# A change to a kernel

A Trainium2 kernel in raw Bass. Each change is traced through the code before it is run; then its result is given, and at the end why.

## The inputs

From the reference program:

~~~python
D_MODEL = 1024
BATCH = 1
SEQ = 256
DEPTH = 1
D_MIX = D_MODEL
ATTN_HEAD_DIM = 64
ATTN_HEADS = (D_MIX // 2) // ATTN_HEAD_DIM
ATTN_WIDTH = ATTN_HEADS * ATTN_HEAD_DIM
DILATED_PATTERNS = ((128, 1), (512, 4), (2048, 16))
ALIBI_MAX_BIAS = 8.0
HGRN_KEY_DIM = 128
HGRN_VAL_DIM = 128
HGRN_HEADS = (D_MIX - ATTN_WIDTH) // HGRN_VAL_DIM
HGRN_WIDTH = HGRN_HEADS * HGRN_VAL_DIM
HGRN_FDIM = HGRN_HEADS * HGRN_KEY_DIM
HGRN_CHUNK = 64
IN_SPLITS = (ATTN_WIDTH, ATTN_WIDTH, ATTN_WIDTH, HGRN_FDIM, HGRN_FDIM, HGRN_FDIM, HGRN_WIDTH, HGRN_WIDTH)
D_IN = 3 * ATTN_WIDTH + 3 * HGRN_FDIM + 2 * HGRN_WIDTH
N_EXPERTS = 16
CAPACITY_FACTOR = 2
D_FF_EXPERT = D_MODEL
NORM_EPS = 1e-6
NEG_INF = -1e30
HEAD_DIM = 64
D_RWKV = D_MODEL // 2
RWKV_HEADS = D_RWKV // HEAD_DIM
DECAY_LORA = 64
ICL_LORA = 64
GATE_LORA = 128
RWKV_GN_EPS = 64e-5
D_MOBA = D_MODEL // 2
MOBA_HEADS = D_MOBA // HEAD_DIM
MOBA_BLOCK = 256
MOBA_TOPK = 3
MOBA_Q_CHUNK = 32
D_SSM = D_MODEL // 2
def setup_inputs(seed=0):
    out = dict(first_inputs(seed))
    for name, value in second_inputs(seed + 1).items():
        if name != "x":
            out[name + "_2"] = value
    return out
def setup_inputs(seed=0):
    import zlib
    import numpy as np
    out = dict(_drawn_inputs(seed))
    spreads = {}
    factors = {'attn_q_norm_w': 5.498,
     'attn_k_norm_w': 5.786,
     'hgrn_lb_fwd': 4.572,
     'hgrn_lb_bwd': 6.532,
     'hgrn_out_norm_w': 3.288,
     'norm2_w': 2.838,
     'rwkv_w2_2': 5.016,
     'rwkv_a0_2': 8.0,
     'rwkv_k_k_2': 37.032,
     'rwkv_k_a_2': 5.346,
     'rwkv_ln_w_2': 34.56,
     'rwkv_ln_b_2': 64.0,
     'ssm_a_re_2': 200.0,
     'ssm_glu_b_2': 58.331,
     'gate_b_2': 4.498,
     'router_group_b_2': 19.154,
     'router_expert_b_2': 17.732,
     'ln2_b_2': 2.735,
     'ssm_a_im_2': 53.736,
     'ssm_b_re_2': 57.872,
     'ssm_b_im_2': 64.0,
     'ssm_c_re_2': 64.0,
     'ssm_c_im_2': 64.0,
     'ssm_log_dt_2': 46.176}
    for name, (base, spread) in spreads.items():
        noise = np.random.default_rng([zlib.crc32(name.encode()), seed]).standard_normal(out[name].shape)
        drawn = base * np.exp(spread * noise) if base else spread * noise
        out[name] = jnp.asarray(drawn.astype(out[name].dtype))
    for name, factor in factors.items():
        out[name] = (out[name] * factor).astype(out[name].dtype)
    return out
~~~

## The kernel

This version passes the check below. Parts that the changes do not touch are left out, as marked.

~~~python
from contextlib import ExitStack
import numpy as np
import concourse.bass as bass
from concourse import mybir
F32 = mybir.dt.float32
ALU = mybir.AluOpType
ACT = mybir.ActivationFunctionType
AXX = mybir.AxisListType.X
P = 128
SEQ = 256
NT = SEQ // P
DM = 1024
KD = DM // P
# ... lines 14 to 18 left out
NG, EPG = 4, 8
NSLOT = 2 * SEQ
ROOM = 64
# ... lines 22 to 26 left out
RMS_EPS, LN_EPS, GN_EPS = 1e-6, 1e-5, 64e-5
# ... lines 28 to 66 left out
ROW_VECTORS = [("out_norm_w", 128), ("router_b", 36), ("mu", 1536), ("w0", HW), ("a0", HW), ("k_k", HW),
               ("k_a", HW), ("r_k", HW), ("gn_w", HW), ("gn_b", HW), ("ln1_w", DM), ("ln1_b", DM),
               ("ln2_w", DM), ("ln2_b", DM)]
SHARED = {
# ... lines 71 to 76 left out
    "pu_out0": ("n1_rows", 2), "ssm_bT": ("n1_T", 4), "ssm_rotated": ("p1_out0", 6),
# ... lines 78 to 105 left out
class Stage:
    def __init__(self, tensor=None, vector=None, scalar=None, gpsimd=None, sync=None, done=None, held=(),
                 mag=None, v=None, y=None, parts=None):
        self.parts = parts
        self.tensor, self.vector, self.scalar, self.gpsimd, self.sync = tensor, vector, scalar, gpsimd, sync
        self.done, self.held, self.mag, self.v, self.y = done, held, mag, v, y
def in_parts(tensor, vector, scalar, **other):
# ... lines 113 to 117 left out
    return Stage(tensor=whole(tensor), vector=whole(vector), scalar=whole(scalar),
# ... lines 119 to 133 left out
class Columns:
    def __init__(self, tensor, start, end):
        self.tensor, self.free_list, self.held, self.log = tensor, [(start, end)], {}, {}
    def take(self, name, n, top=False):
        order = list(enumerate(self.free_list))
        for j, (a, b) in reversed(order) if top else order:
            if b - a >= n:
                a = b - n if top else a
                self.free_list[j] = (self.free_list[j][0], a) if top else (a + n, b)
                self.held[name] = self.log[name] = (a, a + n)
                return self.tensor[:, a:a + n]
        raise MemoryError(f"{name} {n} {self.free_list} {self.held}")
    def release(self, *names):
        for name in names:
            self.free_list.append(self.held.pop(name))
        merged = []
        for a, b in sorted(self.free_list):
            if merged and merged[-1][1] == a:
                merged[-1] = (merged[-1][0], b)
            elif a < b:
                merged.append((a, b))
        self.free_list = merged
# ... lines 156 to 159 left out
def two_blocks(nc, D, const_at, stop=99):
    ctx = ExitStack()
    sems = {}
    def inc(name):
        while name in SHARED:
            name = SHARED[name][0]
        if name not in sems:
            sems[name] = ctx.enter_context(nc.semaphore(name))
        return sems[name]
    def count(name, n):
        base, first = 0, name
        while name in SHARED:
            base += SHARED[name][1]
            name = SHARED[name][0]
        return inc(first), n + base
    with ctx:
# ... lines 176 to 179 left out
        cols = Columns(arena, SLOTS * UNIT, TOTAL)
# ... lines 181 to 191 left out
        vec_sb = cols.take("vec", n_vec)
        vec, a = {}, 0
        for name, n in COLUMN_VECTORS:
            vec[name] = vec_sb[:, a:a + n]
# ... lines 196 to 216 left out
        ident = const("ident")
        begin = ctx.enter_context(nc.sbuf_tensor("begin", [1, E2 + 8], mybir.dt.int32))
        x_sb = cols.take("x", NT * DM).rearrange("p (t d) -> p t d", t=NT)
        def bank(b, n=512):
            return psum[:, b, 0:n]
        def banks(b, n):
            return psum[:, b:b + n, :].rearrange("p b n -> p (b n)")
        class Chain:
            def __init__(self, eng, name):
                self.eng, self.name, self.n = eng, name, 0
            def __call__(self, ins):
                self.n += 1
                ins.then_inc(inc(self.name), 1)
# ... lines 230 to 266 left out
        def load_unit(sp, u, unit):
            src, k, n = unit
# ... lines 269 to 271 left out
            sp.dma_start(slot(u, k, n), src).then_inc(inc(f"slot_loaded{slot_number(u)}"), 16)
        def load_inputs(sp):
            sp.dma_start(x_sb, D["x"].rearrange("(t p) d -> p t d", p=P)).then_inc(inc("x_loaded"), 16)
            sp.dma_start(const_sb[:, 0:STAYS], D["consts"][:, 0:STAYS]).then_inc(inc("first_loaded"), 16)
            sp.dma_start(vec_sb, D["vectors"][:, 0:n_vec]).then_inc(inc("first_loaded"), 16)
            load_unit(sp, 0, first_units[0])
            sp.dma_start(const_sb[:, STAYS:], D["consts"][:, STAYS:n_const]).then_inc(inc("const_loaded"), 16)
            sp.dma_start(rows_a, row_source("out_norm_w", "router_b")).then_inc(inc("const_loaded"), 16)
            sp.dma_start(w_router.rearrange("p (k e) -> p k e", k=KD), D["w_router"].rearrange("k p e -> p k e"))\
# ... lines 281 to 328 stand in the diff
                the_chain["v"] = Chain(dve, "vector_step")
            return the_chain["v"]
        def achain(act):
            if "a" not in the_chain:
                the_chain["a"] = Chain(act, "scalar_step")
# ... lines 334 to 338 left out
        def project(tag, lhs, ready, jobs, lanes=2, v_copy=None, a_copy=None, after=(), places=(0, 1, 2, 3), by_k=None):
            n_places = len(places)
            v_copy = v_copy or (lambda dve, out, src: dve.tensor_copy(out, src))
            a_copy = a_copy or (lambda act, out, src: act.activation(out, src, ACT.Copy))
            def tensor(pe):
                pe.wait_ge(*count(*ready))
                for sem, n in after:
                    pe.wait_ge(*count(sem, n))
                finished = 0
                for j, (u, kind, sub, n, kt, out) in enumerate(jobs):
                    w = slot(u, kt, n)
                    unit_ready(pe, u)
                    if j >= n_places:
                        pe.wait_ge(*count(f"{tag}_out{(j - n_places) % lanes}", (j - n_places) // lanes + 1))
                    b = bank(places[j % n_places])
                    blocks = [(b[:, 0:n], None)] if kind == "tok" else \
                        [(b[:, e * SEQ:(e + 1) * SEQ], (2 * sub + e) * P) for e in range(2)]
                    for o, c in blocks:
                        for k in range(kt):
                            if by_k and j == 0 and c == 0 and k % 2 == 0:
                                pe.wait_ge(*count(*by_k(k)))
                            if kind == "tok":
                                mm = pe.matmul(o, lhs[:, k, sub * P:(sub + 1) * P], w[:, k, :],
                                               start=(k == 0), stop=(k == kt - 1))
                            else:
                                mm = pe.matmul(o, w[:, k, c:c + P], lhs[:, k, :],
                                               start=(k == 0), stop=(k == kt - 1))
                            if finished:
                                mm.then_inc(inc("units_used"), 1)
                                finished = 0
                            if kind == "tok" and k == kt // 2 - 1 or kind == "T" and k == kt - 1 and c // P % 2 == 0:
                                yield
                    mm.then_inc(inc(tag + "_product"), 1)
                    finished = j + 1 == len(jobs) or jobs[j + 1][0] != u
                    if j + 1 < len(jobs):
                        yield
                pe.wait_ge(*count(tag + "_product", len(jobs)))
                pe.sem_inc(inc("units_used"), 1)
            def copies(eng, lane, copy):
                for j, (u, kind, sub, n, kt, out) in enumerate(jobs):
                    if j % lanes == lane:
                        eng.wait_ge(*count(tag + "_product", j + 1))
                        b = bank(places[j % n_places])
                        src = b[:, 0:n] if kind == "tok" else b.rearrange("p (e s) -> p e s", e=2)
                        copy(eng, out, src).then_inc(inc(f"{tag}_out{lane}"), 1)
                        yield
            return in_parts(tensor, lambda dve: copies(dve, 0, v_copy), lambda act: copies(act, 1, a_copy),
# ... lines 386 to 396 stand in the diff
        jobs = [(3 + u, "tok", t, 512, KD, qkv[:, t, 512 * u:512 * u + 512]) for u in range(3) for t in range(NT)]
        proj1 = project("p1", hT, ("n1_T", KD // 2), jobs, after=[("hg_sigmoids", 6)], places=(3,), **by_scalar)
        jobs = [(6 + u, "tok", t, 512, KD, ig[:, t, 512 * u:512 * u + 512]) for u in range(2) for t in range(NT)]
        proj2 = project("p2", hT, ("n1_T", KD // 2), jobs, after=[*proj1.done, ("hg_low", 1)], places=(3, 2), **by_scalar)
        def attention_by_pairs(tag, src, inputs_done, out, mask, norm, qkT=None, banks_free=(), out_banks=(7, 7), second_free=()):
            if qkT is None:
# ... lines 403 to 409 left out
            qk = src[:, :, 0:2 * HW]
            if norm:
                sq, ms, sd = second_half, tiny(32), tiny(32)
# ... lines 413 to 416 left out
            def prepare(dve):
                step = vchain(dve)
                dve.wait_ge(*count(tag + "_squares", NT))
                step(dve.tensor_reduce(ms, sq.rearrange("p (h d) -> p h d", d=HD), AXX, ALU.add))
                dve.tensor_scalar(ms, ms, 1.0 / HD, RMS_EPS, ALU.mult, ALU.add).then_inc(inc(tag + "_ms"), 1)
                yield
                dve.wait_ge(*count(tag + "_sd", 1))
                step(dve.reciprocal(sd, sd))
                for t in range(NT):
                    v = qk[:, t].rearrange("p (h d) -> p h d", d=HD)
                    last = dve.tensor_tensor(v, v, along(sd[:, 16 * t:16 * t + 16], HD, 2), ALU.mult)
                    last.then_inc(inc(tag + "_rows"), 1)
                yield
                for j in range(4):
                    dve.wait_ge(*count(tag + "_turned", j + 1))
                    o, i = qkT[:, 2 * j:2 * j + 2], bank(4 + j).rearrange("p (e s) -> p e s", e=2)
                    w = vec["q_w"] if j < 2 else vec["k_w"]
                    dve.tensor_scalar(o, i, w, HD ** -0.5 if j < 2 else 1.0, ALU.mult, ALU.mult)\
                       .then_inc(inc(tag + "_T"), 1)
                yield
            def gpsimd(pool):
                pool.wait_ge(*count("p1_out0", 4))
                for t in range(NT):
                    pool.tensor_tensor(sq.rearrange("p (t c) -> p t c", t=NT)[:, t], qk[:, t], qk[:, t], ALU.mult)\
                        .then_inc(inc(tag + "_squares"), 1)
            def tensor(pe):
                if norm:
                    pe.wait_ge(*count(tag + "_rows", NT))
# ... lines 445 to 447 left out
                for j in range(4):
                    for c in (2 * j, 2 * j + 1):
                        for t in range(NT):
                            mm = pe.transpose(bank(4 + j)[:, (c % 2) * SEQ + t * P:(c % 2) * SEQ + (t + 1) * P],
                                              src[:, t, c * P:(c + 1) * P], ident)
                    mm.then_inc(inc(tag + "_turned"), 1)
                yield
                pe.wait_ge(*count(tag + "_T", 4))
# ... lines 456 to 465 left out
                def turn(h):
# ... lines 467 to 471 left out
                    for t in range(NT):
                        for k in range(NT):
                            mm = pe.transpose(bank(turned_banks[h % 2])[:, k * SEQ + t * P:k * SEQ + (t + 1) * P],
                                              sc[h % 4][:, t, k * P:(k + 1) * P], ident)
                    mm.then_inc(inc(tag + "_probs_turned"), 1)
                def weigh(p):
# ... lines 478 to 480 left out
                    for k in range(NT):
                        for e in range(2):
                            h = 2 * p + e
                            mm = pe.matmul(weighed(p)[64 * e:64 * e + 64], src[:, k, 2 * HW + h * HD:2 * HW + (h + 1) * HD],
# ... lines 485 to 504 left out
            def softmax(dve):
                step = vchain(dve)
# ... lines 507 to 517 left out
                def divide(h):
                    dve.wait_ge(*count(tag + "_exp", h + 1))
                    step(dve.reciprocal(rden[:, 2 * h:2 * h + 2], den[:, 2 * h:2 * h + 2]))
# ... lines 521 to 553 left out
            def vector(dve):
                if norm:
                    yield from prepare(dve)
                yield from softmax(dve)
            def exps(act):
                if norm:
                    act.wait_ge(*count(tag + "_ms", 1))
                    act.activation(sd, ms, ACT.Sqrt).then_inc(inc(tag + "_sd"), 1)
                else:
                    for j in range(4):
                        act.wait_ge(*count(tag + "_turned", j + 1))
                        act.activation(qkT[:, 2 * j:2 * j + 2], bank(4 + j).rearrange("p (e s) -> p e s", e=2), ACT.Copy,
                                       scale=HD ** -0.5 if j < 2 else 1.0).then_inc(inc(tag + "_T"), 1)
# ... lines 567 to 573 left out
                def exp(h):
                    act.wait_ge(*count(tag + "_max", h + 1))
                    for t in range(NT):
                        ins = act.activation(sc[h % 4][:, t], sc[h % 4][:, t], ACT.Exp, bias=nmax[:, 2 * h + t:2 * h + t + 1],
                                             accum_out=den[:, 2 * h + t:2 * h + t + 1])
                    ins.then_inc(inc(tag + "_exp"), 1)
# ... lines 580 to 600 left out
            if not norm:
                cols.release(tag + "qkT", tag + "odd", tag + "even")
# ... lines 603 to 606 left out
        def hgrn():
# ... lines 608 to 623 left out
            ms, sd = tiny(8), tiny(8)
            lbv = vec["lb"].rearrange("p (d r k) -> p d r k", d=2, r=2)
# ... lines 626 to 634 left out
                    dims.append([2 * n, size // (2 * n)])
                dims.append([n + 1024, 2])
                if n > 1:
                    dims.append([1, n])
                return bass.AP(tensor=ap2.tensor, offset=ap2.offset + t0, ap=dims)
# ... lines 640 to 646 stand in the diff
                        pe.wait_ge(*count("hg_raw_used", j - 3))
# ... lines 648 to 653 stand in the diff
                                mm.then_inc(inc("units_used"), 1)
                    mm.then_inc(inc("hg_projected"), 1)
                pe.wait_ge(*count("hg_projected", 6))
                pe.sem_inc(inc("units_used"), 1)
# ... lines 658 to 680 left out
            def outputs(act):
# ... lines 682 to 685 left out
                act.activation(sd, ms, ACT.Sqrt).then_inc(inc("hg_sd"), 1)
# ... lines 687 to 692 left out
            def bounds(dve):
                step = vchain(dve)
# ... lines 695 to 702 left out
                step(dve.reciprocal(lb_sum, lb_sum))
                dve.tensor_tensor(lb.rearrange("p (d k) -> p d k", d=2), e_view[:, :, 0], sv, ALU.mult)
                step(dve.tensor_tensor(rest.rearrange("p (d k) -> p d k", d=2), e_view[:, :, 1], sv, ALU.mult))
            def gates(dve):
                step = vchain(dve)
# ... lines 708 to 729 left out
            def levels(dve):
                step = vchain(dve)
# ... lines 732 to 756 left out
            def spots(dve):
                step = vchain(dve)
# ... lines 759 to 768 left out
            def rows(dve):
                step = vchain(dve)
# ... lines 771 to 776 left out
                dve.tensor_scalar(ms, ms, 1.0 / P, RMS_EPS, ALU.mult, ALU.add).then_inc(inc("hg_ms"), 1)
                yield
                dve.wait_ge(*count("hg_sd", 1))
                step(dve.reciprocal(sd, sd))
                step(dve.tensor_tensor(o_heads, o_heads, along(sd, P, 2), ALU.mult))
# ... lines 782 to 824 left out
            def products(pe):
# ... lines 826 to 837 left out
                for j in range(2):
                    for c in (2 * j, 2 * j + 1):
                        for t in range(NT):
                            mm = pe.transpose(bank(2 + j)[:, (c % 2) * SEQ + t * P:(c % 2) * SEQ + (t + 1) * P],
                                              o_sb[:, t, c * P:(c + 1) * P], ident)
                    mm.then_inc(inc("hg_turned"), 1)
                    yield
            return Stage(tensor=project_gates, parts=((level_products, products), (bounds, gates, levels, spots, rows),
                                                      (bounds_exp, sigmoids, pairs, outputs)))
        hgrn2 = hgrn()
        cols.release("hT", "qkv", "ig", "daqkT", "daodd", "daeven",
                     "hg_low", "hg_near", "hg_o", "hg_score")
        cols.release("mixT")
        h2 = rest_of_const.take("h2", NT * DM).rearrange("p (t d) -> p t d", t=NT)
# ... lines 852 to 864 left out
        def out_and_route():
            aff = tiny(NT * E1).rearrange("p (t e) -> p t e", t=NT)
            squares, ms, sd, rs = tiny(4), tiny(NT), tiny(NT), tiny(NT)
# ... lines 868 to 958 left out
            def take_other(dve, k):
                dve.wait_ge(*count("r_gathered", 2 + k + 1))
                dve.tensor_scalar(xin[:, FIRST:E1, k], bank(6 + k % 2)[:, 0:others].rearrange("p (e c) -> p e c", c=CAP),
                                  vec["norm2_w_by_four"][:, k:k + 1], None, ALU.mult).then_inc(inc("r_xin"), 1)
            def turn_gated(pe, n):
                src = (gated, crossed)[n // 2].rearrange("p (t c) -> p t c", t=NT)
# ... lines 965 to 976 left out
            def scalar(act):
# ... lines 978 to 981 left out
                def rows(t):
                    act.activation(h2[:, t], x_sb[:, t], ACT.Copy, scale=rs[:, t:t + 1]).then_inc(inc("n2_rows"), 1)
# ... lines 984 to 987 left out
                act.activation(sd, ms, ACT.Sqrt).then_inc(inc("n2_sd"), 1)
                act.wait_ge(*count("n2_rs", 1))
                for t in range(NT):
                    act.wait_ge(*count("r_max", t + 1))
                    ins = act.activation(aff[:, t], logits[t], ACT.Exp, scale=rs[:, t:t + 1], bias=nmax[:, t:t + 1],
                                         accum_out=total[:, t:t + 1])
                ins.then_inc(inc("r_exp"), 1)
                rows(0)
                rows(1)
            def weights_first(dve):
                dve.wait_ge(*count("router_loaded", 16))
                dve.tensor_tensor(wr, wr, along(vec["norm2_w"], E1, 2), ALU.mult).then_inc(inc("r_weighted"), 1)
            def vector(dve):
# ... lines 1001 to 1009 left out
                def highest(t):
# ... lines 1011 to 1013 left out
                    dve.tensor_tensor(nmax[:, t:t + 1], nmax[:, t:t + 1], rs[:, t:t + 1], ALU.mult).then_inc(inc("r_max"), 1)
# ... lines 1015 to 1022 left out
                dve.tensor_scalar(ms, ms, RMS_EPS, None, ALU.add).then_inc(inc("n2_ms"), 1)
# ... lines 1024 to 1026 left out
                dve.reciprocal(rs, sd).then_inc(inc("n2_rs"), 1)
# ... lines 1028 to 1073 left out
        def experts1():
# ... lines 1075 to 1082 left out
            def sync(sp):
                for e in range(E1):
                    for j, (name, half) in enumerate(weights):
# ... lines 1086 to 1094 left out
                        src = D[name][e, 512 * half:512 * half + 512, :].rearrange("(p k) n -> p k n", p=P)
                        if u < U_B2 - 1:
                            sp.dma_start(slot(u, 4, DM), src).then_inc(inc(f"slot_loaded{slot_number(u)}"), 16)
                        else:
                            sp.dma_start(slot(u, 4, DM)[:, 0:2], src[:, 0:2]).then_inc(inc(f"slot_loaded{slot_number(u)}"), 16)
                            sp.dma_start(slot(u, 4, DM)[:, 2:4], src[:, 2:4]).then_inc(inc("last_loaded"), 16)
# ... lines 1101 to 1179 left out
            def vector(dve):
                for e in range(E1):
                    dve.wait_ge(*count("e1_sigmoid", e + 1))
                    dve.tensor_tensor(hid, hid, gate_ps, ALU.mult).then_inc(inc("e1_silu"), 1)
                    dve.wait_ge(*count("e1_silu", e + 1))
                    dve.wait_ge(*count("e1_up", e + 1))
                    dve.tensor_tensor(hid, hid, up_ps, ALU.mult).then_inc(inc("e1_hid"), 1)
                    for k in beside.get(e, ()):
                        take_other(dve, k)
                    if e == 2:
                        gate_all(dve)
                    if e % 4 == 3:
                        dve.wait_ge(*count("e1_down", e + 1))
                        dve.tensor_copy(y_sb[:, 512:1024], y_ps[:, 512:1024]).then_inc(inc("e1_y1"), 1)
                        for j in range(4):
                            dve.wait_ge(*count("e1_combined", e - 3 + j + 1))
                            part = x_sb[:, j % 2, 512 * (j // 2):512 * (j // 2) + 512]
                            dve.tensor_tensor(part, part, bank(5 + j % 2), ALU.add).then_inc(inc("e1_added"), 1)
# ... lines 1198 to 1201 left out
        def ssm_setup():
# ... lines 1203 to 1210 left out
            def scalar(act):
                act.wait_ge(*count("first_loaded", 32))
                act.activation(v["dt"], vec["log_dt"], ACT.Exp).then_inc(inc("ssm_dt"), 1)
# ... lines 1214 to 1262 left out
        def ssm_tables():
# ... lines 1264 to 1269 left out
            def gpsimd(pool):
# ... lines 1271 to 1275 left out
                mul = lambda o, a, b: step(pool.tensor_tensor(o, a, b, ALU.mult))
# ... lines 1277 to 1332 left out
            def tensor(pe):
                for j in range(KD // 2):
                    pe.wait_ge(*count("e1_added", E1 - 2 + 2 * (j // 2)))
                    for k in (2 * j, 2 * j + 1):
                        for t in range(NT):
                            mm = pe.transpose(bank(j)[:, (k % 2) * SEQ + t * P:(k % 2) * SEQ + (t + 1) * P],
                                              x_sb[:, t, k * P:(k + 1) * P], ident)
                    mm.then_inc(inc("b2_turned"), 1)
            def vector(dve):
                for j in (0, 2):
                    dve.wait_ge(*count("b2_turned", j + 1))
                    dve.tensor_copy(x1T[:, 2 * j:2 * j + 2], bank(j).rearrange("p (k s) -> p k s", k=2))\
                       .then_inc(inc("b2_T"), 1)
# ... lines 1346 to 1479 left out
        def glu_gate():
            def scalar(act):
                for sem, n in glu_proj.done:
                    act.wait_ge(*count(sem, n))
                for c in range(4):
                    ins = act.activation(zg[:, 4 + c], zg[:, 4 + c], ACT.Sigmoid, bias=vec["glu_b"][:, 4 + c:5 + c])
                ins.then_inc(inc("glu_sigmoid"), 1)
            def vector(dve):
                for sem, n in glu_proj.done:
                    dve.wait_ge(*count(sem, n))
                dve.wait_ge(*count("glu_sigmoid", 1))
                for c in range(4):
                    ins = dve.scalar_tensor_tensor(ycT[:, c], zg[:, c], vec["glu_b"][:, c:c + 1], zg[:, 4 + c],
                                                   ALU.add, ALU.mult)
                ins.then_inc(inc("glu_out"), 1)
# ... lines 1495 to 1502 left out
        def copy_or_gate(act, out, src):
            if not isinstance(out, int):
                return act.activation(out, src, ACT.Copy)
            for e in range(2):
                ins = act.activation(gates[:, out + e], src[:, e], ACT.Sigmoid, bias=vec["gate_b"][:, out + e:out + e + 1])
# ... lines 1508 to 1511 left out
        def rwkv():
# ... lines 1513 to 1529 left out
            ms, sd, bonus, pc = tiny(16), tiny(16), tiny(16), tiny(16)
# ... lines 1531 to 1537 left out
            L = take("L", 1024).rearrange("p (t g s) -> p t g s", t=NT, g=HEADS)
# ... lines 1539 to 1553 left out
            def scalar(act):
# ... lines 1555 to 1572 left out
                act.activation(sd, ms, ACT.Sqrt).then_inc(inc("rw_sd"), 1)
# ... lines 1574 to 1596 left out
                act.activation(sd, ms, ACT.Sqrt).then_inc(inc("rw_gn_sd"), 1)
# ... lines 1598 to 1602 left out
            def tensor(pe):
# ... lines 1604 to 1629 left out
                for j in range(8):
                    src, half = (kk, r_, aa, k_)[j // 2], j % 2
# ... lines 1632 to 1639 left out
                for j in range(10):
# ... lines 1641 to 1643 left out
                    if j < 8:
                        src, t, par = (bT, kT)[j // 4], j // 2 % 2, j % 2
# ... lines 1646 to 1730 left out
            def vector(dve):
# ... lines 1732 to 1780 left out
                for j in range(8):
                    dve.wait_ge(*count("rw_turned", j + 1))
                    which, half = j // 2, j % 2
                    src = bank(2 + j % 4).rearrange("p (q s) -> p q s", q=2)
# ... lines 1785 to 1790 left out
                for j in range(10):
                    dve.wait_ge(*count("rw_products", j + 1))
                    b = bank(j % 6)
                    if j < 8:
                        out, t, par = (mB, mK)[j // 4], j // 2 % 2, j % 2
                        ins = TT(out[:, t, 4 * par:4 * par + 4], b.rearrange("p (g s) -> p g s", g=4), along(both, 4, 1), mul)
                    else:
                        par = j - 8
                        for t in range(NT):
                            ins = TT(L[:, t, 4 * par:4 * par + 4], b[:, 256 * t:256 * t + 256].rearrange("p (g s) -> p g s", g=4),
                                     along(after, 4, 1), mul)
                    ins.then_inc(inc("rw_products_out"), 1)
# ... lines 1803 to 1874 left out
        def merge():
            branches = ((2, ycT, ("glu_out", 1)), (0, yaT, ("rw_out", 2)), (1, ybT, ("mb_out", 3)))
            jobs = [(place, b, y, ready, j) for place, (b, y, ready) in enumerate(branches) for j in range(KD // 2)]
            def tensor(pe):
                pe.wait_ge(*count("rw_y", NCH))
                for i, (place, b, y, ready, j) in enumerate(jobs):
                    if j == 0:
                        unit_ready(pe, U_UP + place)
                        pe.wait_ge(*count(*ready))
                    if i >= 2:
                        pe.wait_ge(*count("mg_out", i - 1))
                    w = slot(U_UP + place, 4, DM)
                    for e in range(2):
                        d = 2 * j + e
                        for k in range(4):
                            if place == 2 and d == 0 and k == 3:
                                pe.wait_ge(*count("mb_out", 4))
                            mm = pe.matmul(bank(2 + i % 2)[:, e * SEQ:(e + 1) * SEQ], w[:, k, d * P:(d + 1) * P], y[:, k],
                                           start=(k == 0), stop=(k == 3))
                            if place and j == 0 and e == 0 and k == 0:
                                mm.then_inc(inc("units_used"), 1)
                        if e == 0:
                            yield
                    mm.then_inc(inc("mg_products"), 1)
                    if i + 1 < len(jobs):
                        yield
                pe.wait_ge(*count("mg_products", len(jobs)))
                pe.sem_inc(inc("units_used"), 1)
            def vector(dve):
                for sem, n in proj_gates_tail.done + proj_qkv2.done:
                    dve.wait_ge(*count(sem, n))
                g3 = gates.rearrange("p (b d) s -> p b d s", b=3)
                for i, (place, b, y, ready, j) in enumerate(jobs):
                    two_tiles = slice(2 * j, 2 * j + 2)
                    g = g3[:, b, two_tiles]
                    dve.wait_ge(*count("mg_products", i + 1))
                    dve.tensor_tensor(g, g, bank(2 + i % 2).rearrange("p (e s) -> p e s", e=2), ALU.mult)\
                       .then_inc(inc("mg_out"), 1)
                    dve.wait_ge(*count("mg_out", i + 1))
                    if place == 1:
                        dve.tensor_tensor(g, g, g3[:, 2, two_tiles], ALU.add).then_inc(inc("mg_two"), 1)
                    if place == 2:
                        dve.wait_ge(*count("mg_two", j + 1))
                        dve.tensor_tensor(mergedT[:, two_tiles], g, g3[:, 0, two_tiles], ALU.add).then_inc(inc("mg_T"), 1)
                    yield
# ... lines 1920 to 1927 left out
        def layer_norm(tag, ready, w, b):
            mean, ss, sd = tiny(NT), tiny(NT), tiny(NT)
            squares = cols.take(tag + "_squares", DM)
            def vector(dve):
                step = vchain(dve)
                dve.wait_ge(*count(*ready))
                step(dve.tensor_reduce(mean, x_sb, AXX, ALU.add))
                dve.tensor_scalar(mean, mean, -1.0 / DM, None, ALU.mult).then_inc(inc(tag + "_mean"), 1)
                dve.wait_ge(*count(tag + "_ss", NT))
                dve.tensor_scalar(ss, ss, 1.0 / DM, LN_EPS, ALU.mult, ALU.add).then_inc(inc(tag + "_var"), 1)
                dve.wait_ge(*count(tag + "_sd", 1))
                step(dve.reciprocal(sd, sd))
                for t in range(NT):
                    last = dve.tensor_scalar(x_sb[:, t], x_sb[:, t], mean[:, t:t + 1], sd[:, t:t + 1], ALU.add, ALU.mult)
                step(last)
                dve.wait_ge(*count("ln_rows_loaded", 80))
                step(dve.tensor_tensor(x_sb, x_sb, along(ln_rows[w], NT, 1), ALU.mult))
                dve.tensor_tensor(x_sb, x_sb, along(ln_rows[b], NT, 1), ALU.add).then_inc(inc(tag + "_out"), 1)
            def scalar(act):
# ... lines 1947 to 1952 left out
                act.activation(sd, ss, ACT.Sqrt).then_inc(inc(tag + "_sd"), 1)
# ... lines 1954 to 1962 left out
        def out_and_norm():
            ones = cols.take("o2_ones", P)
# ... lines 1965 to 1968 left out
            ms, sd, rs, shift, unread = tiny(NT), tiny(NT), tiny(NT), tiny(NT), tiny(1)
# ... lines 1970 to 2020 left out
            def scalar(act):
                act.activation(unread, ident[:, 0:1], ACT.Sqrt)
                for t in range(NT):
# ... lines 2024 to 2028 left out
                    act.activation(sd[:, t:t + 1], ms[:, t:t + 1], ACT.Sqrt).then_inc(inc("l1_sd"), 1)
# ... lines 2030 to 2080 left out
        def route2():
# ... lines 2082 to 2095 left out
            def tensor(pe):
                pe.wait_ge(*count("r2_chosen", 1))
                for t in range(NT):
                    mm = pe.transpose(bank(5)[0:E2, t * P:(t + 1) * P], er[:, t], ident)
                mm.then_inc(inc("r2_er_turned"), 1)
                pe.wait_ge(*count("r2_ranks", 1))
                how_many = rank[0:E2, SEQ - 1:SEQ]
                before = const("before_upto")[0:E2, 0:E2]
                pe.matmul(bank(6)[0:E2, 0:1], before, how_many, start=True, stop=True)
                pe.matmul(bank(6)[0:1, 32:32 + E2], how_many, before, start=True, stop=True)
                pe.matmul(bank(6)[0:1, 64:64 + E2], how_many, ident[0:E2, 0:E2], start=True, stop=True)\
                  .then_inc(inc("r2_before"), 1)
                pe.wait_ge(*count("r2_numbers", 1))
                for j, of in enumerate((ones_row, local)):
                    for t in range(NT):
                        mm = pe.transpose(bank(7)[:, (2 * j + t) * E2:(2 * j + t + 1) * E2], of[0:E2, t * P:(t + 1) * P],
                                          ident[0:E2, 0:E2])
                mm.then_inc(inc("r2_turned_back"), 1)
                pe.wait_ge(*count("r2_picks", 1))
                pe.wait_ge(*count("l1_rows", NT))
                for k in range(KD):
                    if k >= 4:
                        pe.wait_ge(*count("r2_sorted", k - 3))
                    for t in range(NT):
                        mm = pe.matmul(bank(k % 4), x3n[:, t].rearrange("p (q k) -> p k q", k=KD)[:, k], picks[:, t],
                                       start=(t == 0), stop=(t == NT - 1))
                    mm.then_inc(inc("r2_gathered"), 1)
            def scalar(act):
                act.wait_ge(*count("r2_gmax", 1))
                for t in range(NT):
                    ins = act.activation(eg[:, t], lg[:, t, 0:NG], ACT.Exp, bias=gmax[:, t:t + 1], accum_out=gsum[:, t:t + 1])
                ins.then_inc(inc("r2_group"), 1)
                act.wait_ge(*count("r2_emax", 1))
                for t in range(NT):
                    ins = act.activation(weight2[:, t], em[:, t], ACT.Exp, bias=emax[:, t:t + 1])
                ins.then_inc(inc("r2_exp"), 1)
# ... lines 2132 to 2212 left out
        class Finish:
# ... lines 2214 to 2224 left out
            def scalar(self, act):
                act.activation(self.unread, ident[:, 0:1], ACT.Sqrt)
                for t in range(NT):
                    act.wait_ge(*count("l2_var", t + 1))
                    act.activation(self.sd[:, t:t + 1], self.ms[:, t:t + 1], ACT.Sqrt).then_inc(inc("l2_sd"), 1)
            def rows(self, dve):
                step = vchain(dve)
                dve.wait_ge(*count("ln_rows_loaded", 80))
                for t in range(NT):
                    dve.wait_ge(*count("l2_sd", t + 1))
                    step(dve.reciprocal(self.rs[:, t:t + 1], self.sd[:, t:t + 1]))
                    for n in range(2):
                        c = slice(512 * n, 512 * n + 512)
                        dve.scalar_tensor_tensor(x_sb[:, t, c], bank(2 * t + n), self.mean_var[t][:, 0:1], ln_rows["ln2_w"][:, c],
                                                 ALU.subtract, ALU.mult).then_inc(inc("l2_scaled"), 1)
                        dve.wait_ge(*count("l2_scaled", 2 * t + n + 1))
                        dve.scalar_tensor_tensor(x_sb[:, t, c], x_sb[:, t, c], self.rs[:, t:t + 1], ln_rows["ln2_b"][:, c],
                                                 ALU.mult, ALU.add).then_inc(inc("l2_out"), 1)
        finish = Finish()
        def experts2():
# ... lines 2245 to 2253 left out
            y_sb = cols.take("m2_y", DM)
            in_ps, turned_ps, y_ps = bank(4), bank(5), banks(6, 2)
            def load(sp, q, pair):
                for b, e in ((2 * q, 2 * pair), (2 * q + 1, 2 * pair + 1)):
                    for j, name in enumerate(("expert_w_gate_2", "expert_w_up_2")):
                        src = D[name][bass.ds(e, 1)].rearrange("o d n -> (o d) n")
                        sp.dma_start(buf[b][:, 2048 * j:2048 * (j + 1)], src.rearrange("(p k) n -> p (k n)", p=P))\
                          .then_inc(inc(f"m2_in_loaded{q}"), 16)
            def load_down(sp, q, pair):
                for b, e in ((2 * q, 2 * pair), (2 * q + 1, 2 * pair + 1)):
                    src = D["expert_w_down_2"][bass.ds(e, 1)].rearrange("o d n -> (o d) n")
                    sp.dma_start(buf[b][:, 4096:6144], src.rearrange("(p k) n -> p (k n)", p=P)).then_inc(inc(f"m2_down_loaded{q}"), 16)
# ... lines 2266 to 2294 left out
            def tensor(pe):
                pe.wait_ge(*count("r2_done", 1))
                pe.wait_ge(*count("r2_sorted", KD))
                for j in range(4):
                    pe.matmul(bank(j), residual, x_sb[:, j // 2, 512 * (j % 2):512 * (j % 2 + 1)], start=True, stop=False)
                def loop(subs):
# ... lines 2301 to 2313 left out
                    def body(g, last):
                        for u in range(R):
# ... lines 2316 to 2319 left out
                            for f in range(2):
                                pe.transpose(turned_ps[:, f * P:(f + 1) * P], by_two[:, f], ident)
                            for t in range(NT):
                                mm = pe.transpose(turned_ps[:, (2 + t) * P:(3 + t) * P], picked[u % 2][:, t * P:(t + 1) * P], ident)
# ... lines 2324 to 2349 left out
            def scalar(act):
# ... lines 2351 to 2353 left out
                def loop(subs):
                    R = 2 * subs
                    def take_tokens(g, u):
                        pair, sub, q = place_of(g, u, subs)
                        for h in range(2):
                            at = act.value_load(begin[:, bass.ds(pair * 2 + h, 1)], min_val=0, max_val=NSLOT)
                            ins = act.activation(tokens[u % 2][:, :, ROOM * h:ROOM * (h + 1)],
                                                 sorted_T[:, :, bass.ds(at + ROOM * sub, ROOM)], ACT.Copy)
                        ins.then_inc(inc("m2_tokens"), 1)
# ... lines 2363 to 2381 left out
            def vector(dve):
                def loop(subs):
                    R = 2 * subs
                    step = vchain(dve)
# ... lines 2386 to 2418 left out
            cols.release("m2_y")
            return Stage(tensor=tensor, vector=vector, scalar=scalar, sync=sync)
        moe2 = experts2()
        def store(sp):
            for t in range(NT):
                for n in range(2):
                    c = slice(512 * n, 512 * n + 512)
                    sp.wait_ge(*count("l2_out", 2 * t + n + 1))
                    sp.dma_start(D["out"][t * P:(t + 1) * P, c], x_sb[:, t, c]).then_inc(inc("out_stored"), 16)
# ... lines 2428 to 2430 left out
        def _(sp):
            load_inputs(sp)
            moe1.sync(sp)
            load_block2(sp)
            moe2.sync(sp)
# ... lines 2436 to 2442 stand in the diff
            take_turns(pe, "aaaa" + "hh" + "ta" + "ta" + "ta" + "ta" + "tt" + "txt" + "hh" + "txtx" + "txtx" + "ttxt" + "xt",
                       a=proj2.parts[0], t=attention1.parts[0], h=hgrn_products, x=routing.parts[5])
            routing.tensor(pe)
            moe1.tensor(pe)
# ... lines 2447 to 2453 left out
                       g=lambda pe: beside_rwkv, r=rwkv7.parts[0], t=attention2.parts[0], m=merged.parts[0])
            out_norm2.tensor(pe)
            routing2.tensor(pe)
            moe2.tensor(pe)
# ... lines 2458 to 2464 stand in the diff
            gates(dve)
            heads1 = attention1.parts[1](dve)
            take_turns(dve, "lllllll" + "l" + "t" + "l" + "t", l=levels, t=lambda dve: (next(heads1) for _ in range(2)))
            spots(dve)
# ... lines 2469 to 2484 left out
        def _(act):
            norm1.scalar(act)
# ... lines 2487 to 2524 left out
def kernel(**inputs):
# ... lines 2526 to 2535 left out
    vectors = {
        "norm1_w": column(a("norm1_w")[0], 8), "norm2_w": column(a("norm2_w")[0], 8),
# ... lines 2538 to 2575 left out
    D = {n: nc.dram_tensor("in_" + n, v.shape, F32, kind="ExternalInput").ap() for n, v in arrays.items()}
    D["out"] = nc.dram_tensor("out", (SEQ, DM), F32, kind="ExternalOutput").ap()
    two_blocks(nc, D, const_at)
    r = run_bass_kernel_spmd(nc, [{"in_" + n: v for n, v in arrays.items()}], core_ids=[0])
    return r.results[0]["out"].reshape(1, SEQ, DM)
~~~

## The check

Each version is built for the chip and then run in the instruction-level simulator with its race detector on. The run must end, and the outputs must be finite and agree with the reference within bounds. A version can fail by a data race, a semaphore race, a deadlock, NaN or inf, wrong values, a read of memory that it has not written, or a refusal by the build. The simulator fills memory that was never written with NaN and refuses most reads of bytes that still belong to an earlier tile. The race detector takes semaphore waits and drains, with what follows from them, as order. Queue order serves between TensorE's matmuls and transposes, except in the row-tile case below; on another engine it does not order a compute instruction's write after an earlier compute instruction's read, whatever the distance. It also counts as data races, when nothing orders them, two engines on one PSUM bank and 32-partition quadrant, reads included; two matmuls from different row tiles of one tiling mode into one bank and quadrant; and two Pool instructions in which different Q7 cores both read or both write the same 16 partitions, the cores being counted from each operand's start partition. A wait on an engine's compute instruction covers its earlier compute instructions. Most reads of SBUF or PSUM bytes last written under another tensor's name are refused, padding included.

## Change 1, to the kernel above

~~~diff
--- before.py
+++ after.py
@@ -281,48 +281,51 @@
               .then_inc(inc("router_loaded"), 16)
             for u, unit in enumerate(first_units[1:], 1):
                 load_unit(sp, u, unit)
-        def rms_rows(tag, src, ready, out, scratch):
+        def norm_turned(tag, src, out, weight, scratch, ones, diagonal, spread):
             ss, sd, rs = tiny(2), tiny(2), tiny(2)
             def scalar(act):
-                act.wait_ge(*count(*ready))
+                act.wait_ge(*count(tag + "_ones", 1))
+                act.activation(sd, ones[:, 0:2], ACT.Sqrt).then_inc(inc(tag + "_root_ready"), 1)
+                act.wait_ge(*count(tag + "_root_ready", 1))
+                act.wait_ge(*count("x_loaded", 16))
                 for t in range(NT):
                     act.activation(scratch, src[:, t], ACT.Square, accum_out=ss[:, t:t + 1])\
                        .then_inc(inc(tag + "_squares"), 1)
                     act.wait_ge(*count(tag + "_squares", t + 1))
                 act.wait_ge(*count(tag + "_ms", 1))
                 act.activation(sd, rs, ACT.Sqrt).then_inc(inc(tag + "_sd"), 1)
-            def vector(dve):
-                dve.wait_ge(*count(tag + "_squares", NT))
-                dve.tensor_scalar(rs, ss, 1.0 / DM, RMS_EPS, ALU.mult, ALU.add).then_inc(inc(tag + "_ms"), 1)
-                dve.wait_ge(*count(tag + "_sd", 1))
-                dve.wait_ge(*count(*ready))
-                vchain(dve)(dve.reciprocal(rs, sd))
-                for t in range(NT):
-                    dve.tensor_scalar(out[:, t], src[:, t], rs[:, t:t + 1], None, ALU.mult)\
-                       .then_inc(inc(tag + "_rows"), 1)
-            return Stage(scalar=scalar, vector=vector)
-        def transpose_rows(tag, src, out, ready, weight=None):
             def tensor(pe):
                 pe.wait_ge(*count("first_loaded", 32))
-                pe.wait_ge(*count(*ready))
+                pe.wait_ge(*count("x_loaded", 16))
                 for j in range(KD // 2):
                     for k in (2 * j, 2 * j + 1):
                         for t in range(NT):
                             mm = pe.transpose(bank(j)[:, (k % 2) * SEQ + t * P:(k % 2) * SEQ + (t + 1) * P],
                                               src[:, t, k * P:(k + 1) * P], ident)
                     mm.then_inc(inc(tag + "_turned"), 1)
+                pe.wait_ge(*count(tag + "_rows", 1))
+                pe.matmul(bank(7, SEQ), ones, diagonal, start=True, stop=True).then_inc(inc(tag + "_spread"), 1)
             def vector(dve):
+                step = vchain(dve)
+                dve.memset(ones, 1.0).then_inc(inc(tag + "_ones"), 1)
                 dve.wait_ge(*count("first_loaded", 32))
+                dve.wait_ge(*count(tag + "_squares", NT))
+                dve.wait_ge(*count(tag + "_root_ready", 1))
+                dve.tensor_scalar(rs, ss, 1.0 / DM, RMS_EPS, ALU.mult, ALU.add).then_inc(inc(tag + "_ms"), 1)
+                dve.wait_ge(*count(tag + "_sd", 1))
+                step(dve.reciprocal(rs, sd))
+                for t in range(NT):
+                    last = dve.tensor_scalar(diagonal[:, t * P:(t + 1) * P], ident, rs[:, t:t + 1], None, ALU.mult)
+                last.then_inc(inc(tag + "_rows"), 1)
+                dve.wait_ge(*count(tag + "_spread", 1))
+                step(dve.tensor_copy(spread, bank(7, SEQ)))
                 for j in range(KD // 2):
                     dve.wait_ge(*count(tag + "_turned", j + 1))
                     for k in (2 * j, 2 * j + 1):
-                        src_ps = bank(j)[:, (k % 2) * SEQ:(k % 2 + 1) * SEQ]
-                        if weight is None:
-                            ins = dve.tensor_copy(out[:, k], src_ps)
-                        else:
-                            ins = dve.tensor_scalar(out[:, k], src_ps, weight[:, k:k + 1], None, ALU.mult)
-                    ins.then_inc(inc(tag + "_T"), 1)
-            return Stage(tensor=tensor, vector=vector)
+                        last = dve.scalar_tensor_tensor(out[:, k], bank(j)[:, (k % 2) * SEQ:(k % 2 + 1) * SEQ], weight[:, k:k + 1],
+                                                        spread, ALU.mult, ALU.mult)
+                    last.then_inc(inc(tag + "_T"), 1)
+            return Stage(tensor=tensor, vector=vector, scalar=scalar)
         the_chain = {}
         def vchain(dve):
             if "v" not in the_chain:
@@ -386,11 +389,10 @@
                          done=[(f"{tag}_out{n}", (len(jobs) + lanes - 1 - n) // lanes) for n in range(lanes)])
         mixT = cols.take("mixT", KD * SEQ).rearrange("p (k s) -> p k s", k=KD)
         hT = cols.take("hT", KD * SEQ).rearrange("p (k s) -> p k s", k=KD)
-        xn = cols.take("xn", NT * DM).rearrange("p (t d) -> p t d", t=NT)
         scratch = cols.take("scratch", DM)
-        norm1 = rms_rows("n1", x_sb, ("x_loaded", 16), xn, scratch)
-        turn1 = transpose_rows("n1", xn, hT, ("n1_rows", NT), vec["norm1_w"])
-        cols.release("xn", "scratch")
+        norm1 = norm_turned("n1", x_sb, hT, vec["norm1_w"], scratch, cols.take("n1_ones", P), cols.take("n1_diagonal", SEQ),
+                            cols.take("n1_spread", SEQ))
+        cols.release("scratch", "n1_ones", "n1_diagonal", "n1_spread")
         qkv = cols.take("qkv", NT * 3 * HW).rearrange("p (t c) -> p t c", t=NT)
         ig = cols.take("ig", NT * 2 * HW).rearrange("p (t c) -> p t c", t=NT)
         by_scalar = dict(lanes=1, v_copy=lambda act, out, src: act.activation(out, src, ACT.Copy))
@@ -640,7 +642,6 @@
             def raw(j):
                 return bank(j % 4)
             def project_gates(pe):
-                pe.wait_ge(*count("n1_T", KD // 2))
                 for j in range(6):
                     unit_ready(pe, j // 2)
                     if j >= 4:
@@ -648,6 +649,8 @@
                     for e in range(2):
                         c = (2 * (j % 2) + e) * P
                         for k in range(KD):
+                            if j == 0 and e == 0 and k % 2 == 0:
+                                pe.wait_ge(*count("n1_T", k // 2 + 1))
                             mm = pe.matmul(raw(j)[:, e * SEQ:(e + 1) * SEQ], slot(j // 2, KD, 512)[:, k, c:c + P], hT[:, k],
                                            start=(k == 0), stop=(k == KD - 1))
                             if j in (2, 4) and e == 0 and k == 0:
@@ -2436,7 +2439,7 @@
             store(sp)
         @block.tensor
         def _(pe):
-            turn1.tensor(pe)
+            norm1.tensor(pe)
             hgrn2.tensor(pe)
             level_products, hgrn_products = hgrn2.parts[0]
             take_turns(pe, "pppp" + "llp" * 8, p=proj1.parts[0], l=level_products)
@@ -2458,7 +2461,6 @@
         @block.vector
         def _(dve):
             norm1.vector(dve)
-            turn1.vector(dve)
             ssm_par.vector(dve)
             bounds, gates, levels, spots, hgrn_rows = hgrn2.parts[1]
             bounds(dve)
~~~

### Trace

1. The diff, in order:
 - `rms_rows` and `transpose_rows` merge into `norm_turned`. It adds buffers ones, diagonal and spread, uses banks 0 to 3 and 7, and uses semaphores n1_ones, n1_root_ready, n1_squares, n1_ms, n1_sd, n1_rows, n1_spread, n1_turned and n1_T.
 - The call site drops `xn` (2048 columns) and takes 128 + 256 + 256 columns instead.
 - `project_gates` replaces one wait for n1_T 4 by waits of 1 to 4 inside its first eight matmuls.
 - The tensor block calls `norm1.tensor`, and the vector block drops `turn1.vector`.

2. Scalar start. `dve.memset(ones, 1.0)` increments n1_ones to 1. ACT waits for 1, then writes sd from `ones[:, 0:2]`, a [128, 2] shape equal to sd, and n1_root_ready becomes 1. Does the second Sqrt overwrite sd unordered? ACT itself waits root_ready 1, so the first write has finished. ss gets its two accumulator columns, with n1_squares at 1 and 2, and each trip waits for its own increment before scratch is rewritten. DVE waits squares 2, writes rs, and gives n1_ms. ACT then reads rs and gives n1_sd, and DVE's `reciprocal(rs, sd)` follows n1_sd. The overwrite of rs comes after ACT's read.

3. Diagonal. After `step(...)`, whose Chain counts and increments on this reciprocal (its remaining lines are left out), t=0 writes diagonal columns 0..127 as ident times rs[:, 0], and t=1 writes 128..255. The increment sits on the last one: `last.then_inc(inc(tag + "_rows"), 1)`. A wait on an engine's compute instruction covers its earlier compute instructions, so PE's wait for n1_rows 1 covers both writes and the memset. ident comes with first_loaded 32, which both PE and DVE wait for.

4. The spread product. ones [128,128] transposed times diagonal [128,256] gives rs of token s in every partition, 256 fp32 = 1024 bytes in bank 7. It has start=True, so no old bits matter. DVE waits n1_spread 1 before the copy. Is bank 7 shared at that moment with another engine? PE next writes banks 0 upward in the gate projection, behind n1_T.

5. The scaling. For k=0 it reads bank 0 columns 0..255, for k=1 bank 0 columns 256..511, and for k=7 bank 3 columns 256..511. The inputs are one PSUM tensor, one SBUF tensor and a [P,1] scalar. The Trainium skill's PSUM page allows at most one tensor input from PSUM, without counting pointer scalars, so this is legal. The value is x transposed times weight[d] times rs[s], the same normalised row as before. The increments come at k=1,3,5,7, so n1_T ends at 4, matching `"ssm_bT": ("n1_T", 4)` and the waits `("n1_T", KD // 2)`.

6. Gate projection. At j=0, e=0, k=0 PE waits n1_T 1, so DVE has finished bank 0 before PE overwrites it, and hT 0 and 1 are written. At k=2, 4 and 6 it waits 2, 3 and 4, each covering hT k and k+1. Does j=1 hit bank 1 while DVE reads it? PE passed n1_T 4 at k=6, so all four banks are free. This closes.

7. Released space. `scratch`, `n1_ones`, `n1_diagonal` and `n1_spread` can be reused by qkv or ig. Projections p1 and p2 wait n1_T 4. That follows DVE's last spread read and, through n1_spread, PE's reads of ones and diagonal. It also follows ACT's scratch writes through squares. No early reuse there. The space taken is smaller than before.

8. Names that other code counts on. n1_rows formerly received an increment for each t, NT = 2 in total. Now it receives 1. Does anything still assume 2? SHARED contains `"pu_out0": ("n1_rows", 2)`, and the diff leaves that line alone. `count("pu_out0", n)` adds base 2 and returns n + 2, while `inc("pu_out0")` resolves to the n1_rows semaphore. The semaphore therefore stands at 1 when the first pu_out0 increment comes, where the base requires 2.

9. Numbers for the pu projection. Its name fits `inc(f"{tag}_out{lane}")` with tag pu; its call is left out. After m lane-0 copies the semaphore holds 1 + m. A wait for `("pu_out0", m)` needs m + 2, so it is met only after copy m + 1. Early waits in `project`, such as j=4 with four places and two lanes, ask for 1, that is 3. This is met once lane-0 copies of jobs 0 and 2 have landed, which PE's earlier products already allow. Such a wait is only delayed.

10. The last wait. `done` lists `(f"{tag}_out{n}", (len(jobs) + lanes - 1 - n) // lanes)`, which for lane 0 is the total M of its copies. A consumer waits for M + 2 while the semaphore ends at 1 + M. No later lane-0 copy exists. Could another increment supply the missing one? The printed code shows none on n1_rows beyond these, and lines 71 to 76 of SHARED are left out. Any further name chained here would have its own base, computed for the same old total. The consumer's wait is not printed, but the output of a projection has to be ordered for its reader, and `.done` is the printed means used by proj2, glu_proj and the merge. The reader would block for ever.

11. Does a race come before that? The n1_rows wait for 1 can be met only by the diagonal increment, since pu copies come much later on DVE. If lane 0 is on DVE, as in the printed default, both increments come from one engine in order. The waits are too strict rather than too loose, so they expose no unfinished data. ones, diagonal and spread are each written before being read, and bank 7's 256 columns are written before the copy.

12. Weighing: the new norm arithmetic, its banks and the staggered n1_T waits hold. The fault is the lost increment under pu_out0's base of 2, which leaves the final wait one short on every schedule. The forecast is a run that stops with engines waiting, in the second block. The remaining doubt is the unprinted SHARED lines and the unprinted pu consumer.

Verdict before the run: it deadlocks (chance of passing: 4 in 100).

### Result

The version deadlocked.

~~~text
DeadlockException: Deadlock detected!
simulate(): machine quiescent with 36 timeline(s) still parked — deadlock:
  core 0 I-286: parked on SemWait { wait: SyncWait { sync_type: semaphore, id: 107, ant_name: Some("units_used"), wait_mode: sem_ge_imm, wait_value: Some(108), wait_reg: None }, receive_overhead_ns: 0 }
  core 0 I-2937: parked on SemWait { wait: SyncWait { sync_type: semaphore, id: 134, ant_name: Some("n1_rows"), wait_mode: sem_ge_imm, wait_value: Some(3), wait_reg: None }, receive_overhead_ns: 12 }
  core 0 I-6286: parked on SemWait { wait: SyncWait { sync_type: semaphore, id: 146, ant_name: Some("p2_product"), wait_mode: sem_ge_imm, wait_value: Some(6), wait_reg: None }, receive_overhead_ns: 7 }
[cut]
~~~

## Trying a fix

Step 8 found this fault: I-2937 waits for `n1_rows` 3, which is `pu_out0` 1 plus the stale base 2, while `norm_turned` now gives one increment. The base must become 1; names chained through it follow. `ssm_bT` keeps its 4. The message is cut.

~~~diff
--- before.py
+++ after.py
@@ -75,5 +75,5 @@
     "rw_W": ("r_logits", 2), "rw_DW": ("r_aff_turned", 1), "rw_WD": ("r_slots_turned", 1),
     "rw_xv": ("r_gathered", 10), "rw_x1": ("r_gated_turned", 4), "b2_T": ("n1_ms", 1),
-    "pu_out0": ("n1_rows", 2), "ssm_bT": ("n1_T", 4), "ssm_rotated": ("p1_out0", 6),
+    "pu_out0": ("n1_rows", 1), "ssm_bT": ("n1_T", 4), "ssm_rotated": ("p1_out0", 6),
     "ssm_scanned": ("da_ms", 1), "ssm_y": ("da_rows", 2), "ssm_gelu_inner": ("p2_out0", 4),
     "ssm_gelu": ("da_T", 4), "pg_out0": ("da_biased", 8), "glu_out": ("da_max", 8),
~~~

With base 1, the first `pu_out0` copy brings `n1_rows` to 2, which is what a wait for `pu_out0` 1 then asks, and the last copy meets the last wait. The norm itself still waits for `n1_rows` 1. No space or increment changes. What remains is a left-out SHARED entry that names `n1_rows` directly, or a race on the reused columns that the deadlock hid; both seem unlikely. Chance of passing: 90 in 100.

The patched version passed the check.

The run confirms that base 1 matches the single `n1_rows` increment; the patched version was not run on a chip. The patch cures the fault, adds no order and keeps the whole change. Another place to mend is `norm_turned`: an increment for each `t`, with PE waiting for `NT` so that both diagonal halves stay covered, would keep base 2.

## Why change 1 failed

The deciding rule comes from `count`: a chained name's wait is its own count plus the base, so the base has to equal the increments made under the first name. Before the change, `rms_rows` gave one increment for each `t`, and these two matched the 2. A chip would be harmed too: the hang page of the Trainium skill names an unsatisfiable semaphore wait as a cause of a hang (not run).

The trace in hindsight. The forecast was right, and steps 8 and 10 decided it: one increment against a base of 2, and a wait that the remaining copies cannot meet. Step 9's "Such a wait is only delayed" is not borne out: a wait for 3, the lowest that `pu_out0` can ask, never returned. That step guessed at four places and two lanes, and the call is left out. Whether the parked wait stands in `project` or at a consumer is not printed, so step 10's unprinted consumer stays open. Its doubt about another name supplying the missing increment is settled: none did before the stop.

To carry over. When a rewrite changes how often a semaphore is incremented, compare its new total with the base that any name chained to it assumes. Then ask of every wait that is left one short, not only of the last, whether the increment it still needs can come while that wait is parked.
